# A change to a kernel

A Trainium2 kernel in raw Bass. Each change is traced through the code before it is run; then its result is given, and at the end why.

## The inputs

From the reference program:

~~~python
D_MODEL = 1024
BATCH = 1
SEQ = 512
DEPTH = 1
CHUNK = 64
Q_BLOCK = 128
HEAD_DIM = 64
N_DIFF_HEADS = 4
N_SB_HEADS = 8
DIFF_WIDTH = N_DIFF_HEADS * 2 * HEAD_DIM
SB_WIDTH = N_SB_HEADS * HEAD_DIM
MIX_WIDTH = DIFF_WIDTH + SB_WIDTH
IN_WIDTH = 3 * MIX_WIDTH
D_FF = 4 * D_MODEL
ROPE_THETA = 10000.0
NORM_EPS = 1e-6
N_MOD = 6
DEPTH_2 = 2
N_MIXERS = 2
EXPAND = 2
D_INNER = EXPAND * D_MODEL
CONV_WIDTH = 31
CONV_IN_PROJ = 3 * D_INNER
RET_HEADS = 4
RET_QK_DIM = D_MODEL // RET_HEADS
RET_V_DIM = D_INNER // RET_HEADS
RET_IN_PROJ = 2 * RET_HEADS * RET_QK_DIM + 2 * D_INNER
CHUNK_2 = 128
ROPE_BASE = 10000.0
EPS = 1e-6
N_CONV_LAYERS = (DEPTH_2 + 1) // 2
N_RET_LAYERS = DEPTH_2 // 2
_first_inputs = second_inputs
_narrow_inputs = second_inputs
M_HEADS = 8
M_DQK = 64
M_DV = 128
M_QK = M_HEADS * M_DQK
M_V = M_HEADS * M_DV
M_CONV = 4
S_HEADDIM = 64
S_INNER = D_MODEL
S_HEADS = S_INNER // S_HEADDIM
S_GROUPS = 4
S_STATE = 128
S_CONV = 4
D_FF_3 = 2752
FFN_CONV = 3
def setup_inputs(seed=0):
    out = dict(first_inputs(seed))
    for name, value in second_inputs(seed + 1).items():
        if name != "x":
            out[name + "_2"] = value
    for name, value in third_inputs(seed + 2).items():
        if name != "x":
            out[name + "_3"] = value
    return out
def setup_inputs(seed=0):
    import zlib
    import numpy as np
    out = dict(_drawn_inputs(seed))
    spreads = {}
    factors = {'mix_norm_g': 3.235, 'lambda_q1': 5.858, 'lambda_k2': 8.0, 'diff_subln_g': 4.43}
    for name, (base, spread) in spreads.items():
        noise = np.random.default_rng([zlib.crc32(name.encode()), seed]).standard_normal(out[name].shape)
        drawn = base * np.exp(spread * noise) if base else spread * noise
        out[name] = __import__('jax').numpy.asarray(drawn.astype(out[name].dtype))
    for name, factor in factors.items():
        out[name] = (out[name] * factor).astype(out[name].dtype)
    return out
~~~

## The kernel

This version passes the check below. Parts that the changes do not touch are left out, as marked.

~~~python
import math
from contextlib import ExitStack, contextmanager
import concourse.bass as bass
import numpy as np
from concourse import mybir
F32 = mybir.dt.float32
F32R = mybir.dt.float32r
I32 = mybir.dt.int32
ALU = mybir.AluOpType
ACT = mybir.ActivationFunctionType
AX_X = mybir.AxisListType.X
ds = bass.ds
P = 128
S = 512
NB = S // P
D = 1024
KC = D // P
TW = 256
# ... lines 19 to 71 left out
    for _ in range(3):
# ... lines 73 to 81 left out
def col(st, name, c, rows=P):
# ... lines 83 to 85 left out
def sems(nc, ctx, prefix, names):
    taken = {s.num for s in FINISHED}
    made = []
    for n in names.split():
        s = ctx.enter_context(nc.semaphore(f"{prefix}_{n}"))
        while s.num in taken:
            s = ctx.enter_context(nc.semaphore(f"{prefix}_{n}_instead_of_{s.num}"))
        made.append(s)
    CURRENT.extend(made)
    SEMS_OF.setdefault(id(ctx), []).extend(made)
    return made
class Part:
    def __init__(self, ctx):
        self.ctx, self.programs, self.inner = ctx, {}, []
# ... lines 100 to 109 left out
def meeting(nc, name):
    ctx = ExitStack()
    met, = sems(nc, ctx, name, "met")
    part = Part(ctx)
    def meet(e):
        e.drain().then_inc(met, 1)
        e.wait_ge(met, 3)
    def follow(e):
        e.wait_ge(met, 3)
    part.tensor(meet)
    part.scalar(meet)
    part.vector(meet)
    part.follow = follow
    return part
def zeroing(steps, passed=None):
    part = Part(ExitStack())
    done = [s for step in steps if isinstance(step, Part) for s in SEMS_OF.get(id(step.ctx), [])]
    @part.sync
    def _(sp):
        if passed:
            sp.wait_ge(*passed)
        for s in done:
            sp.sem_clear(s)
# ... lines 133 to 137 left out
    for n, part in enumerate(parts):
        before = meeting(nc, f"{name}{n}")
# ... lines 140 to 148 left out
        def _(sp):
            for s in FINISHED:
                sp.sem_clear(s)
        for part in parts:
# ... lines 153 to 156 left out
    for part in parts:
# ... lines 158 to 161 left out
def load_parts(nc, st, t):
    ctx = ExitStack()
# ... lines 164 to 170 left out
    moves, r, st.col0 = [], 0, {}
# ... lines 172 to 174 left out
        st.col0[name] = r
# ... lines 176 to 211 left out
    part, behind_norm, beside_weights, columns, lam_part = (Part(c) for c in (ctx, *(ExitStack() for _ in range(4))))
    part.c_act = c_act
    part.first_turned = turned, 1
    @part.sync
    def _(sp):
        sp.dma_start(xt, t["x"][0].rearrange("(b p) n -> p b n", p=P)).then_inc(x_in, 16)
# ... lines 218 to 233 left out
    def _(act):
        for dst, src in other_moves[AT_ONCE:AT_ONCE + BEHIND_NORM]:
            act.dma_start(dst, src).then_inc(rows_in, 16)
# ... lines 237 to 247 left out
        for half in range(2):
# ... lines 249 to 252 left out
    def _(act):
        act.wait_ge(lam_done, 1)
        act.activation(st.small[:, 2:4], st.small[:, 0:2], ACT.Exp).then_inc(lam_done, 1)
    @part.gpsimd
    def _(pool):
        pool.memset(rows.rearrange("p s n -> p (s n)"), 0.0).then_inc(cleared, 1)
    @part.tensor
    def _(pe):
        pe.wait_ge(squares_in, 16)
        pe.wait_ge(x_in, 16)
        for c in range(KC):
            if c >= 4:
                pe.wait_ge(x_out, c - 3)
            for b in range(NB):
                mm = pe.transpose(st.PS[:, c % 4, b * P:(b + 1) * P], xt[:, b, c * P:(c + 1) * P], st.ident)
            mm.then_inc(xt_turned, 1)
        pe.wait_ge(first_rows_in, 16 * len(first_moves))
        pe.transpose(st.PS[:, 7, 0:P], rows[:, 0, :], st.ident).then_inc(turned, 1)
    @part.vector
    def _(dve):
        for e, c in st.eps.items():
            ins = dve.memset(c, e)
        ins.then_inc(params_out, 1)
    @columns.tensor
    def _(pe):
        pe.wait_ge(rows_in, 16 * len(other_moves))
        for s in range(1, 8):
            mm = pe.transpose(st.PS[:, 4 + (s - 1) // 4, (s - 1) % 4 * P:(s - 1) % 4 * P + used[s]],
                              rows[0:used[s], s, :], st.ident[0:used[s], 0:used[s]])
        mm.then_inc(turned, 1)
    @columns.scalar
    def _(act):
        act.wait_ge(turned, 2)
        act.activation(st.params[:, P:5 * P], st.PS[:, 4, :], ACT.Copy)
        act.activation(st.params[:, 5 * P:n_rows], st.PS[:, 5, 0:tail_rows], ACT.Copy).then_inc(params_out, 1)
# ... lines 288 to 302 left out
    part.eps_in = params_out, 1
    return part, behind_norm, beside_weights, columns, lam_part
def modulation_parts(nc, st, t, c_act, first_turned, norm_sum):
    ctx = ExitStack()
# ... lines 307 to 309 left out
    landed = sems(nc, ctx, "ada", " ".join(f"landed{s}" for s in range(N)))
    free = sems(nc, ctx, "ada", " ".join(f"free{s}" for s in range(N)))
    asked, added, by_pe, later_added, later_summed = sems(
# ... lines 313 to 321 left out
    part, rest, later_v = (Part(c) for c in (ctx, ExitStack(), ExitStack()))
# ... lines 323 to 328 left out
    def _(sp):
        for n in range(first):
            load(sp, SLOT(n % N), n % N, n // N, n * TW)
        sp.wait_ge(free[0], rounds + 1)
# ... lines 333 to 339 left out
    def _(pool):
        for s in range(N):
            pool.nop().then_inc(free[s], 1)
# ... lines 343 to 377 left out
    def _(dve):
        dve.wait_ge(c_act, 1)
        for k, n in enumerate(by_dve):
            dve.wait_ge(landed[n % N], 16 * (n // N) + 16)
            accumulate(dve, SLOT(n % N), sums[:, 2 * k, :], sums[:, 2 * k + 1, :])
            dve.drain().then_inc(added, 1)
            dve.sem_inc(free[n % N], 1)
# ... lines 385 to 392 left out
    def _(dve):
        dve.wait_ge(*first_turned)
        dve.tensor_copy(st.params[:, 0:P], st.PS[:, 7, 0:P])
        dve.wait_ge(by_pe, 1)
        dve.drain()
        bias_and_gain(dve, 0, 2 * KC, 0, "mix_norm_g")
    @later_v.vector
    def _(dve):
        dve.drain()
        with dve.Fori(0, later // N) as i:
            for s in range(N):
                dve.wait_ge(landed[s], i * 16 + 16 * (rounds + 1))
                even = later_sums[:, ds(i * N + s, 1), :]
                accumulate(dve, LATER_SLOT(s)[:, :, :], even.rearrange("p a n -> p (a n)"), odd_sum)
                dve.drain().then_inc(free[s], 1)
                dve.tensor_tensor(even.rearrange("p a n -> p (a n)"), even.rearrange("p a n -> p (a n)"), odd_sum, ALU.add)
                dve.drain().then_inc(later_added, 1)
# ... lines 410 to 412 left out
        def _(pe):
            pe.wait_ge(later_added, n1)
            for n in range(n0, n1):
                for b in range(2):
                    mm = pe.matmul(st.PS[:, 6, 2 * (first + n) + b:2 * (first + n) + b + 1],
                                   later_sums[:, n, b * P:(b + 1) * P], st.ones[:, 0:1], start=True, stop=True)
            mm.then_inc(later_summed, 1)
# ... lines 420 to 424 left out
    def _(dve):
        dve.wait_ge(later_summed, len(later_pe))
        bias_and_gain(dve, 2 * KC, 6 * KC, 1, "ffn_norm_g")
    part.second_slot_free = second_slot_free
    first_slot_read = free[0], rounds + 1 + later // N
    return part, rest, load_later, later_v, later_pe, later_end, first_slot_read
def norm_part(nc, st, name, src, width, eps, gain, shift=None, out=None, split=None, centre=False,
              silu=False, times=None, tmp=None, scratch=None, src_ready=None, banks=(4, 5), banks_free=None):
    ctx = ExitStack()
    n = len(src)
    squared, added, rstd_in, scaled = sems(nc, ctx, name, "squared added rstd scaled")
    total, centred = sems(nc, ctx, name, "total centred") if centre else [None, None]
    silued, timed = sems(nc, ctx, name, "silued timed") if silu else [None] * 2
    hi_in, lo_in = sems(nc, ctx, name, "hi lo") if split else [None, None]
    scratch = st.spare[:, 0:6, :] if scratch is None else scratch
# ... lines 440 to 445 left out
    part = Part(ctx)
    part.out_ready = lambda c: (scaled, c + 1)
    part.ready = lambda k: (lo_in, k + 1)
    @part.tensor
    def _(pe):
        if banks_free:
            pe.wait_ge(*banks_free())
        if centre:
            for c in range(n):
                pe.wait_ge(*src_ready(c))
# ... lines 456 to 461 left out
    def _(act):
        act.drain()
        for c in range(n):
            if centre:
                act.wait_ge(centred, c + 1)
            elif src_ready:
                act.wait_ge(*src_ready(c))
# ... lines 469 to 475 left out
        def hi(c):
            if times:
                act.wait_ge(timed, c + 1)
            if shift and not silu and not out:
                act.activation(split[0][c], y[c], ACT.Identity, bias=shift[c]).then_inc(hi_in, 1)
            else:
                act.activation(split[0][c], y[c], ACT.Copy).then_inc(hi_in, 1)
        LAG = 3 if silu else 0
        for c in range(n + LAG):
            if c < n and (silu or split or shift_after):
                act.wait_ge(scaled, c + 1)
                if silu:
                    act.activation(y[c], y[c], ACT.Silu, bias=shift[c]).then_inc(silued, 1)
# ... lines 489 to 494 left out
    def _(dve):
# ... lines 496 to 504 left out
        def lo(c):
            dve.wait_ge(hi_in, c + 1)
            dve.scalar_tensor_tensor(split[1][c], y[c], shift[c] if b_folded else 0.0,
                                     split[0][c].bitcast(F32), ALU.add, ALU.subtract).then_inc(lo_in, 1)
        MULT, LO = 2, (5 if times else 3)
        dve.drain()
        for c in range(n + LO):
            if c < n:
                dve.scalar_tensor_tensor(y[c], src[c], gain[c], rstd, ALU.mult, ALU.mult).then_inc(scaled, 1)
# ... lines 514 to 519 left out
def first_norm_parts(nc, st, src, eps, gain, shift, hi, lo, tmp, scratch, eps_in):
    ctx = ExitStack()
    squared, added, rstd_in, scaled, hi_in, lo_in = sems(nc, ctx, "n1", "squared added rstd scaled hi lo")
    sums, apply = Part(ctx), Part(ExitStack())
    SUMSQ, rstd = st.PS[:, 5, :], scratch[:, 5, :]
    def norm_sum(pe, c):
        pe.wait_ge(squared, c + 1)
        pe.matmul(SUMSQ, st.ones, scratch[:, c % 4, :], start=(c == 0), stop=(c == KC - 1)).then_inc(added, 1)
    @sums.scalar
    def _(act):
        act.drain()
        for c in range(KC):
            if c >= 4:
                act.wait_ge(added, c - 3)
            act.activation(scratch[:, c % 4, :], src[c], ACT.Square).then_inc(squared, 1)
# ... lines 535 to 538 left out
        act.activation(rstd, scratch[:, 0, :], ACT.Exp, scale=-0.5).then_inc(rstd_in, 1)
    @apply.scalar
    def _(act):
        for c in range(KC):
            act.wait_ge(scaled, c + 1)
            act.activation(hi[c], tmp[c], ACT.Identity, bias=shift[c]).then_inc(hi_in, 1)
    @apply.vector
    def _(dve):
        def low(c):
            dve.wait_ge(hi_in, c + 1)
# ... lines 549 to 552 left out
        for c in range(KC + 2):
            if c < KC:
                dve.scalar_tensor_tensor(tmp[c], src[c], gain[c], rstd, ALU.mult, ALU.mult).then_inc(scaled, 1)
# ... lines 556 to 558 left out
class EarlyNorm:
    def __init__(self, nc, st, name, src_seg, eps, gain, split, shift=None, inner=None, scratch=19):
        self.nc, self.st, self.src, self.eps, self.gain, self.split = nc, st, src_seg, eps, gain, split
        self.shift, self.inner = shift, inner
        self.ctx = ExitStack()
        (self.raw_hi, self.raw_lo, self.squared, self.added, self.total, self.rstd_in, self.made, self.hi_in,
         self.lo_in) = sems(
# ... lines 566 to 568 left out
        if inner:
            self.mixed, self.gained, self.rescaled = sems(nc, self.ctx, name, "mixed gained rescaled")
        A = st.A
# ... lines 572 to 581 left out
        src_seg.after = self.after_tile
        self.part = Part(self.ctx)
# ... lines 584 to 593 left out
    def scalar(self, act):
        st, X = self.st, self.st.X
        def squares(c):
            act.wait_ge(*self.src.result_ready(c))
# ... lines 598 to 605 left out
        def raw(c):
            act.activation(self.RH[c], X[:, c, :], ACT.Copy, scale=self.gain[c]).then_inc(self.raw_hi, 1)
# ... lines 608 to 627 left out
        for c in range(8):
            act.wait_ge(self.made, c + 1)
            y = st.PS[:, 4 + c % 2, :]
            if self.shift:
                act.activation(self.split[0][c], y, ACT.Identity, bias=self.shift[c]).then_inc(self.hi_in, 1)
            else:
                act.activation(self.split[0][c], y, ACT.Copy).then_inc(self.hi_in, 1)
        for c in range(8 * bool(self.inner)):
            act.activation(X[:, c, :], X[:, c, :], ACT.Copy, scale=self.inner[3][c]).then_inc(self.gained, 1)
    def raw_low(self, dve, c):
        dve.wait_ge(self.raw_hi, c + 1)
        dve.scalar_tensor_tensor(self.RL[c], self.st.X[:, c, :], self.gain[c], self.RH[c].bitcast(F32),
# ... lines 640 to 651 left out
    def vector(self, dve):
        st, X = self.st, self.st.X
# ... lines 654 to 656 left out
        if self.inner:
# ... lines 658 to 662 left out
            dve.scalar_tensor_tensor(self.acc[0], self.sq[1][0], self.eps, self.sums[0],
                                     ALU.mult, ALU.add).then_inc(self.mixed, 1)
        dve.wait_ge(self.rstd_in, 1)
        def low(c):
            dve.wait_ge(self.hi_in, c + 1)
            dve.scalar_tensor_tensor(self.split[1][c], st.PS[:, 4 + c % 2, :], self.shift[c] if self.shift else 0.0,
                                     self.split[0][c].bitcast(F32), ALU.add, ALU.subtract).then_inc(self.lo_in, 1)
        for c in range(9):
# ... lines 671 to 673 left out
            if c < 8:
                dve.scalar_tensor_tensor(st.PS[:, 4 + c % 2, :], X[:, c, :], self.gain[c], self.rstd,
# ... lines 676 to 694 left out
    def take(self, dve, acc):
        st = self.st
# ... lines 697 to 703 left out
            dve.drain()
            parts = v[:, 0:4].rearrange("p (b n) -> p b n", n=2)
            dve.tensor_tensor(v[:, 4:6], parts[:, :, 0], parts[:, :, 1], ALU.add)
            dve.drain()
            for b in range(2):
                dve.tensor_scalar(self.first[:, b, :], self.first[:, b, :], v[:, 4 + b:5 + b], None, ALU.add)
# ... lines 710 to 716 stand in the diff
        self.added, self.total, self.centred, self.squared, self.summed, self.rstd_in, self.scaled, self.hi_in, \
            self.lo_in = sems(nc, self.ctx, name, "added total centred squared summed rstd scaled hi lo")
# ... lines 719 to 725 stand in the diff
        self.TOTAL, self.SUMSQ = st.PS[:, 4, :], st.PS[:, 5, :]
        src_seg.after = self.after_tile
        self.part = Part(self.ctx)
        self.part.scalar(self.scalar)
        self.part.vector(self.vector)
        self.part.tensor(self.tensor)
    def ready(self, k):
        return self.lo_in, k + 1
    def after_tile(self, dve, i, p):
        X = self.st.X
        for c in (4 * i + 2 * p, 4 * i + 2 * p + 1):
# ... lines 737 to 739 left out
            if self.pre:
                dve.wait_ge(self.gained, c + 1)
                dve.tensor_tensor(self.own[0], self.own[0], self.own[c], ALU.add)
            dve.tensor_tensor(self.acc, X[:, 0, :] if c == 1 else self.acc, X[:, c, :],
                              ALU.add).then_inc(self.added, 1)
    def tensor(self, pe):
        X, ones = self.st.X, self.st.ones
        pe.wait_ge(self.added, 5)
        pe.matmul(self.TOTAL, ones, self.acc, start=True, stop=False)
        for c in (6, 7):
            pe.wait_ge(*((self.gained, c + 1) if self.pre else self.src.result_ready(c)))
            mm = pe.matmul(self.TOTAL, ones, X[:, c, :], start=False, stop=(c == 7))
        mm.then_inc(self.total, 1)
        if self.pre:
            for n, k in enumerate((0, 6, 7)):
                pe.matmul(self.SUMSQ, ones, self.own[k], start=(n == 0), stop=False)
        for c in range(KC):
            pe.wait_ge(self.squared, c + 1)
            pe.matmul(self.SUMSQ, ones, self.sq[c % 4], start=(c == 0 and not self.pre),
                      stop=(c == KC - 1)).then_inc(self.summed, 1)
    def scalar(self, act):
        st, X = self.st, self.st.X
        act.drain()
        for c in range(KC if self.pre else 0):
            act.wait_ge(*self.src.result_ready(c))
            if 3 <= c < 6:
                act.wait_ge(self.added, c - 2)
            act.activation(self.own[c], X[:, c, :], ACT.Square, scale=self.weight)
            act.drain()
            act.activation(X[:, c, :], X[:, c, :], ACT.Copy, scale=self.pre[0][c]).then_inc(self.gained, 1)
        for c in range(KC):
            act.wait_ge(self.centred, c + 1)
            if c >= 4:
                act.wait_ge(self.summed, c - 3)
            act.activation(self.sq[c % 4], X[:, c, :], ACT.Square).then_inc(self.squared, 1)
        act.wait_ge(self.summed, KC)
# ... lines 776 to 781 stand in the diff
        for c in range(KC):
            act.wait_ge(self.lo_in, c + 1)
            act.activation(X[:, c, :], X[:, c, :], ACT.Identity, bias=self.bias[c])
    def vector(self, dve):
        X = self.st.X
        dve.wait_ge(self.total, 1)
        dve.tensor_scalar(self.mean, self.TOTAL, 1.0 / D, None, ALU.mult)
        dve.drain()
        for c in range(KC):
            dve.tensor_tensor(X[:, c, :], X[:, c, :], self.mean, ALU.subtract).then_inc(self.centred, 1)
        dve.wait_ge(self.rstd_in, 1)
        dve.drain()
        def low(c):
            dve.wait_ge(self.hi_in, c + 1)
            dve.scalar_tensor_tensor(self.split[1][c], X[:, c, :], self.bias[c], self.split[0][c].bitcast(F32),
                                     ALU.add, ALU.subtract).then_inc(self.lo_in, 1)
        for c in range(KC + 2):
# ... lines 799 to 805 stand in the diff
    dve.drain()
    dve.tensor_tensor(st.vec[:, :, 1], columns, st.vec[:, :, 0].bitcast(F32), ALU.subtract)
def split_part(nc, st, name, src, hi, lo):
    ctx = ExitStack()
    made, hi_in, lo_in = sems(nc, ctx, name, "made hi lo")
    part = Part(ctx)
    part.ready = lambda k: (lo_in, k + 1)
    @part.scalar
    def _(act):
        act.wait_ge(made, 1)
        for c in range(len(src)):
            act.activation(hi[c], src[c], ACT.Copy).then_inc(hi_in, 1)
    @part.vector
    def _(dve):
        dve.drain().then_inc(made, 1)
        for c in range(len(src)):
            dve.wait_ge(hi_in, c + 1)
            dve.tensor_tensor(lo[c], src[c], hi[c].bitcast(F32), ALU.subtract).then_inc(lo_in, 1)
    return part
class Phase:
    def __init__(self, col0, act=None, dve=None, order=None, takes=None, more=None, act_more=None, halves=None):
        self.col0, self.act, self.dve, self.more, self.act_more = col0, act, dve, more, act_more
        self.halves = halves
        self.order = order or ("act+dve" if act and dve else "act" if act else "dve")
        self.takes = takes
        self.stages = self.order in ("act+dve", "dve+act", "gate")
class Seg:
    def __init__(self, w, rhs, rounds, phases, stride=2 * TW, mode="features", row0=0, rows=D, width=TW, ready=None):
        self.w, self.rhs, self.rounds, self.phases, self.mode = w, rhs, rounds, phases, mode
        self.row0, self.rows, self.stride, self.width, self.ready = row0, rows, stride, width, ready
        self.k_order = None
        self.made_by = self.beside = self.beside_load = self.after = self.early = None
        for p, ph in enumerate(phases):
            if ph.order == "act+dve" and ph.takes is None:
                ph.takes = p
# ... lines 841 to 849 left out
    def result_ready(self, chunk):
        if self.made_by is not None:
# ... lines 852 to 866 left out
def seg_tiles(eng, seg, peel=False):
# ... lines 868 to 872 left out
    peel = peel or seg.early is not None
# ... lines 874 to 884 left out
def weights_part(nc, st, name, steps):
    ctx = ExitStack()
    landed = sems(nc, ctx, name, "landed0 landed1")
    freed = sems(nc, ctx, name, "acc_free0 acc_free1")
    split_done, multiplied, staged, posted, taken, asked, made, rounded = sems(
# ... lines 890 to 911 left out
        before = sum((g.base + q) % 2 == slot for q in range(p))
# ... lines 913 to 921 left out
    part = Part(ctx)
    part.inner = [g for g in steps if isinstance(g, Part)]
# ... lines 924 to 1040 left out
    def _(act):
        for s in range(SLOTS):
            act.nop().then_inc(freed[s], 1)
        def round_stage(g, ph, i, p):
            act.wait_ge(made, g.made_at(i, p))
            act.activation(ph.halves[0][:, ds(i * 4 + 2 * p, 2), :], st.stage[:, p, :, :],
                           ACT.Copy).then_inc(rounded, 1)
# ... lines 1048 to 1076 left out
def to_chunks(st, c0, func=ACT.Copy, scale=1.0, step=4):
# ... lines 1078 to 1093 left out
def add_to_x(st, gate=None, x_scale=1.0):
# ... lines 1095 to 1106 left out
def rope_parts(nc, st, t, tables_free, groups=((0, 4, 1), (5, 2, 6), (3, 7))):
    ctx = ExitStack()
    tables_in, rotated, by_sin, done = sems(nc, ctx, "rope", "tables_in rotated by_sin done")
# ... lines 1110 to 1116 left out
    def _(sp):
        sp.wait_ge(*tables_free)
        sp.dma_start(st.spare[:, 0:2, :], t["rope"]).then_inc(tables_in, 16)
    def group(chunks_of):
        part = Part(ExitStack())
        @part.tensor
        def _(pe):
            for c in chunks_of:
                n = ORDER.index(c)
                if BANK[n] in BANK[:n]:
                    pe.wait_ge(by_sin, max(k for k in range(n) if BANK[k] == BANK[n]) + 1)
                pe.matmul(ROTATED(c), st.sq["rot"], st.A[:, c, :], start=True, stop=True).then_inc(rotated, 1)
        @part.vector
        def _(dve):
            dve.wait_ge(tables_in, 16)
            for c in chunks_of:
                dve.wait_ge(rotated, ORDER.index(c) + 1)
                dve.tensor_tensor(SINED(c), ROTATED(c), sin, ALU.mult).then_inc(by_sin, 1)
                dve.tensor_tensor(st.A[:, c, :], st.A[:, c, :], cos, ALU.mult)
            dve.drain()
            for c in chunks_of:
                dve.tensor_tensor(st.A[:, c, :], st.A[:, c, :], SINED(c), ALU.add).then_inc(done, 1)
            dve.drain()
        return part
    return tables, [group(g) for g in groups], lambda h: (done, max(ORDER.index(h), ORDER.index(4 + h)) + 1)
def attention_part(nc, st, rope_done, hi, lo):
    ctx = ExitStack()
    (scored, maxed, exped, weighted, turned, wt_copied, summed, squared, ss_in, rstd_in, head_out) = sems(
        nc, ctx, "diff", "scored maxed exped weighted turned wt_copied summed squared ss rstd head_out")
    z_in, logged, sp_in, joined, suffixed, a_in, pv_done, pair_out, opened, hi_in, lo_in = sems(
# ... lines 1147 to 1149 left out
    last = DH * NB
# ... lines 1151 to 1159 left out
    Z, L, SP, AW = flat(st.PS[:, 0:3, :]), flat(st.spare[:, 1:4, :]), flat(st.spare[:, 4:7, :]), flat(st.spare[:, 7:10, :])
# ... lines 1161 to 1167 left out
    part = Part(ctx)
    part.ready = lambda k: (lo_in, SPLIT.index(k) + 1)
    part.k_order = SPLIT
    part.first_head_done = head_out, 1
    @part.tensor
    def _(pe):
# ... lines 1174 to 1183 left out
        def turn(n):
# ... lines 1185 to 1192 left out
            mm.then_inc(turned, 1)
# ... lines 1194 to 1203 left out
        def square_sum(h):
            pe.wait_ge(squared, h + 1)
            pe.wait_ge(wt_copied, min(NB * h + NB + 1, last))
            pe.matmul(TURNED, st.ones, SQ, start=True, stop=True).then_inc(ss_in, 1)
        def logits(h, blocks):
            c, half = h // 2, slice(64 * (h % 2), 64 * (h % 2) + 64)
# ... lines 1210 to 1247 left out
        def values(h):
            c, half = h // 2, slice(64 * (h % 2), 64 * (h % 2) + 64)
# ... lines 1250 to 1435 left out
    def _(pool):
        for h in range(SH - 1):
            pool.wait_ge(sp_in, later_of(h))
            if h:
                pool.wait_ge(suffixed, first_of(h - 1))
            pool.tensor_tensor(JOINED, area(SP, 1, 2), area(SP, 2), ALU.add)
            pool.drain()
            pool.tensor_tensor(JOINED[:, P:2 * P], JOINED[:, P:2 * P], area(SP, 3), ALU.add).then_inc(joined, 1)
    return part
def rotary_parts(nc, st, t, memory_free, chunk_ready):
    ctx = ExitStack()
# ... lines 1447 to 1452 left out
    def _(sp):
        sp.wait_ge(*memory_free)
        sp.dma_start(posi, t["positions_2"].to_broadcast([P, S])).then_inc(pos_in, 16)
    @sines.scalar
    def _(act):
        act.wait_ge(angled, 1)
        act.activation(sin, ang, ACT.Sin)
        act.activation(half_sin, ang, ACT.Sin, scale=0.5).then_inc(sine, 1)
# ... lines 1461 to 1470 left out
        for part in TWO_PI:
# ... lines 1472 to 1494 left out
def retention_part(nc, st, t):
    ctx = ExitStack()
    decay_in, scored, decayed, pv_done, copied, squared, added, ss_in, rstd_in, normed = sems(
# ... lines 1498 to 1503 left out
    part, release = Part(ctx), Part(ExitStack())
    @part.sync
    def _(sp):
        sp.dma_start(st.spare[:, 0:4, :], t["decay"]).then_inc(decay_in, 16)
# ... lines 1508 to 1591 left out
    def _(pe):
        pe.wait_ge(decayed, NB * RET_HEADS)
        pe.wait_ge(copied, NB * RET_HEADS)
    @release.scalar
    def _(act):
        act.wait_ge(normed, NB * RET_HEADS)
# ... lines 1598 to 1606 left out
def gates_parts(nc, st, rows_ready):
    ctx = ExitStack()
    biased, logged, scanned, turned, m_ready, floor_in = sems(nc, ctx, "gates", "biased logged scanned turned m floor")
    hs = slice(0, M_HEADS)
    g_i, g_f, t1, t2, F, negM, floor, one = (st.A[hs, c, :] for c in range(24, 32))
    part, rest = Part(ctx), Part(ExitStack())
# ... lines 1613 to 1643 left out
    def _(act):
        act.preload_act_table_set(EXP_AND_LOG)
        act.wait_ge(biased, 1)
        act.activation(t1, g_f, ACT.Abs)
        act.drain()
        act.activation(t1, t1, ACT.Exp, scale=-1.0)
        act.drain()
        act.activation(t1, t1, ACT.Ln, bias=1.0).then_inc(logged, 1)
        act.wait_ge(m_ready, 1)
        act.activation(floor, t2, ACT.Exp, scale=-1.0).then_inc(floor_in, 1)
    @rest.tensor
    def _(pe):
        pe.wait_ge(scanned, 1)
        pe.wait_ge(floor_in, 1)
        for n, rows in enumerate((g_i, floor)):
            for b in range(NB):
                at = (n * NB + b) * M_HEADS
                mm = pe.transpose(st.PS[:, 6, at:at + M_HEADS], rows[:, b * P:(b + 1) * P], st.ident[hs, hs])
        mm.then_inc(turned, 1)
    return part, rest
def mlstm_part(nc, st):
    ctx = ExitStack()
    (scored, spread, exped, weighted, pv_done, kept, squared, measured, rstd_in, scaled, turned, head_out) = sems(
        nc, ctx, "ml", "scored spread exped weighted pv kept squared measured rstd scaled turned head_out")
# ... lines 1668 to 1679 left out
    part = Part(ctx)
    @part.tensor
    def _(pe):
        def score(h, b):
            c, half = h // 2, slice(64 * (h % 2), 64 * (h % 2) + 64)
# ... lines 1685 to 1705 left out
        def turn(h):
            pe.wait_ge(scaled, h + 1)
# ... lines 1708 to 1711 left out
            mm.then_inc(turned, 1)
# ... lines 1713 to 1726 left out
    def _(act):
# ... lines 1728 to 1740 left out
        def out(h):
            act.wait_ge(turned, h + 1)
# ... lines 1743 to 1745 left out
        for h in range(M_HEADS):
            for b in range(NB):
# ... lines 1748 to 1750 left out
                act.activation(W(h, b)[:, at(b)], st.PS[:, 2 + h % 2, at(b)], ACT.Exp,
                               bias=st.cols[:, 16 * b + h:16 * b + h + 1]).then_inc(exped, 1)
# ... lines 1753 to 1763 left out
    def _(dve):
# ... lines 1765 to 1778 left out
        def scale(h):
# ... lines 1780 to 1783 left out
            ins.then_inc(scaled, 1)
# ... lines 1785 to 1817 left out
def steps_parts(nc, st, rows_ready):
    ctx = ExitStack()
    biased, logged, rate_in, dt_in, summed, ended, decayed, turned, free, cols_in = sems(
# ... lines 1821 to 1823 left out
    part, rest = Part(ctx), Part(ExitStack())
# ... lines 1825 to 1852 left out
    def _(dve):
        dve.wait_ge(turned, 1)
        dve.tensor_scalar(st.cols[:, 0:64], st.PS[:, 6, 0:64], -1.0, None, ALU.mult)
        dve.tensor_copy(st.cols[:, 64:128], st.PS[:, 6, 64:128])
        dve.tensor_copy(st.spare[:, 9, 64:192], st.PS[:, 6, 128:256])
        dve.drain().then_inc(cols_in, 1)
    @part.scalar
    def _(act):
# ... lines 1861 to 1868 left out
        act.activation(t1, t1, ACT.Ln, bias=1.0).then_inc(logged, 1)
# ... lines 1870 to 1875 left out
    def _(pe):
        pe.wait_ge(dt_in, 1)
        pe.wait_ge(summed, 1)
        pe.wait_ge(decayed, 1)
        for n, rows in enumerate((total, dt, grown, left)):
            for b in range(NB):
                mm = pe.transpose(st.PS[:, 6, 64 * n + 16 * b:64 * n + 16 * b + 16], rows[:, b * P:(b + 1) * P],
                                  st.ident[hs, hs])
        mm.then_inc(turned, 1)
    return part, rest
def mamba_inputs_part(nc, st, name, first, x_ready, banks_free):
    ctx = ExitStack()
    turned, scaled = sems(nc, ctx, name, "turned scaled")
    XT = st.A[:, 0:8, :].rearrange("p (b c) n -> p b (c n)", b=NB)
    dt = st.cols[:, 64:128].rearrange("p (b h) -> p b h", b=NB)
    part = Part(ctx)
    part.done = (scaled, 4)
    @part.tensor
    def _(pe):
        pe.wait_ge(*banks_free)
        for c in range(first, first + 4):
            pe.wait_ge(*x_ready(c))
            for b in range(NB):
                mm = pe.transpose(st.PS[:, 4 + c % 4, b * P:(b + 1) * P], st.A[:, 16 + c, b * P:(b + 1) * P], st.ident)
            mm.then_inc(turned, 1)
    @part.vector
    def _(dve):
        for c in range(first, first + 4):
            dve.wait_ge(turned, c - first + 1)
            dve.tensor_tensor(XT[:, :, c * P:(c + 1) * P].rearrange("p b (r n) -> p b r n", r=2),
                              st.PS[:, 4 + c % 4, :].rearrange("p (b r n) -> p b r n", b=NB, r=2),
                              dt[:, :, 2 * c:2 * c + 2].unsqueeze(3).to_broadcast([P, NB, 2, 64]),
                              ALU.mult).then_inc(scaled, 1)
    return part
def mamba_parts(nc, st, b_ready, x_done):
    ctx = ExitStack()
    (bt_in, bt_kept, end_in, dec_in, cb_in, kept, xd_in, s_in, state_in, spread, exped, weighted, pv_done, crossed,
     joined, turned, out_in) = sems(
# ... lines 1914 to 1930 left out
    turn, front, part = Part(ExitStack()), Part(ExitStack()), Part(ctx)
# ... lines 1932 to 1943 left out
    def _(pe):
        pe.wait_ge(*x_done)
        for g in range(S_GROUPS):
            pe.wait_ge(*b_ready(g))
        for b in range(NC):
            for g in range(S_GROUPS):
                mm = pe.transpose(st.PS[:, 4 + b, g * P:(g + 1) * P], st.A[:, 24 + g, b * P:(b + 1) * P], st.ident)
            mm.then_inc(bt_in, 1)
        pe.matmul(st.PS[:, 7, 0:64], st.ident[:, P - 1:P].to_broadcast([P, P]), st.spare[:, 9, 64:128],
                  start=True, stop=True).then_inc(end_in, 1)
    @turn.scalar
    def _(act):
        for b in range(NC):
            act.wait_ge(bt_in, b + 1)
            act.activation(BT[b], st.PS[:, 4 + b, :], ACT.Copy).then_inc(bt_kept, 1)
        act.wait_ge(end_in, 1)
        act.activation(st.spare[:, 9, 192:256], st.PS[:, 7, 0:64], ACT.Copy).then_inc(dec_in, 1)
    @front.gpsimd
    def _(pool):
        pool.wait_ge(*x_done)
        for b in range(NC):
            if b == 2:
                pool.wait_ge(s_in, 1)
            pool.tensor_tensor(heads_of(XD[b]), heads_of(XT[:, b, :]),
                               left[:, b, :].unsqueeze(2).to_broadcast([P, S_HEADS, 64]), ALU.mult).then_inc(xd_in, 1)
    @front.tensor
    def _(pe):
        state(pe, 0)
    @part.tensor
    def _(pe):
# ... lines 1974 to 2001 left out
        def back(c):
# ... lines 2003 to 2007 left out
            mm.then_inc(turned, 1)
# ... lines 2009 to 2037 left out
    def _(act):
        act.wait_ge(s_in, 1)
        act.activation(STATE[0], S_NEW, ACT.Copy).then_inc(state_in, 1)
        for h in range(S_HEADS):
# ... lines 2042 to 2044 left out
            for q in range(NB):
                ins = act.activation(W(h)[:, q * P:(q + 1) * P], st.PS[:, h % 2, q * P:(q + 1) * P], ACT.Exp,
                                     bias=st.cols[:, 16 * q + h:16 * q + h + 1])
            ins.then_inc(exped, 1)
    @part.vector
    def _(dve):
# ... lines 2051 to 2079 left out
        def skip(c):
            dve.wait_ge(turned, c + 1)
# ... lines 2082 to 2103 left out
def group_norm_parts(nc, st, src, gain, hi, lo, src_ready):
    ctx = ExitStack()
    squared, ss_in, rstd_in, scaled, hi_in, done = sems(nc, ctx, "gn", "squared ss rstd scaled hi done")
    SQ = lambda c: st.spare[:, 8 + c, :]
    squares, part = Part(ctx), Part(ExitStack())
    part.ready = lambda k: (done, k + 1)
    @squares.scalar
    def _(act):
        for c in range(8):
            act.wait_ge(*src_ready(c))
            act.activation(SQ(c), src[c], ACT.Square).then_inc(squared, 1)
    @part.tensor
    def _(pe):
        pe.wait_ge(squared, 8)
        for g in range(S_GROUPS):
            pe.matmul(st.PS[:, 4 + g, :], st.ones, SQ(2 * g), start=True, stop=False)
            pe.matmul(st.PS[:, 4 + g, :], st.ones, SQ(2 * g + 1), start=False, stop=True).then_inc(ss_in, 1)
    @part.scalar
    def _(act):
        act.preload_act_table_set(EXP_AND_LOG)
        for g in range(S_GROUPS):
            act.wait_ge(ss_in, g + 1)
            act.activation(SQ(2 * g), st.PS[:, 4 + g, :], ACT.Ln, bias=st.eps_col(1e-6), scale=1.0 / (2 * P))
            act.drain()
            act.activation(SQ(2 * g), SQ(2 * g), ACT.Exp, scale=-0.5).then_inc(rstd_in, 1)
        for c in range(8):
            act.wait_ge(scaled, c + 1)
            act.activation(hi[c], src[c], ACT.Copy).then_inc(hi_in, 1)
    @part.vector
    def _(dve):
        dve.drain()
        for c in range(8 + 3):
            if c < 8:
                dve.wait_ge(rstd_in, c // 2 + 1)
                dve.scalar_tensor_tensor(src[c], src[c], gain[c], SQ(c // 2 * 2),
                                         ALU.mult, ALU.mult).then_inc(scaled, 1)
            if c >= 3:
# ... lines 2141 to 2176 stand in the diff
        for b, m in enumerate(rows):
            w = weight(taps - 1 - back, b, m)
            if back == 0:
                ins = e.tensor_scalar(out[0:m, b, :], acc[0:m, b, :], w, None, ALU.mult)
            else:
                ins = e.scalar_tensor_tensor(out[0:m, b, back:S], acc[0:m, b, 0:S - back], w,
# ... lines 2183 to 2186 left out
def param(st, name, c, m=P):
    return st.params[0:m, ds(c + st.col0[name], 1)]
def conv_tiles(st, w, rhs, n, col0, dst, name, bias, taps, first=0):
# ... lines 2190 to 2192 left out
    def act(e, acc, i, p):
        for b in range(2):
            x = st.A[:, ds(i * 4 + (dst + 2 * p + b), 1), :]
            ins = e.activation(x, x, ACT.Silu, bias=param(st, bias, i * 4 + (2 * p + b + first)))
        return ins
    return tiles(w, rhs, n, col0, act=act, dve=dve, order="dve+act")
def conv_module_steps(nc, st, w, rhs, rescale):
    ctx = ExitStack()
    products, half_in, begun, gate_free, pool_done, going, summed = sems(
        nc, ctx, "dw", "products half_in begun gate_free pool_done going summed")
    pad = CONV_K - 1
    U = st.spare[:, 0:3, :].rearrange("p c n -> p (c n)")[:, 0:2 * (S + 32)].rearrange("p (b n) -> p b n", b=2)
    gate = st.spare[:, 3:5, :]
    sums = st.PS[:, 4:8, :]
    halfway = st.spare[:, 5:7, :]
    wts = st.spare[:, 9, 0:2 * CONV_K].rearrange("p (k b) -> p k b", b=2)
    pool_sum = st.spare[:, 10:12, :]
    PROD = (pool_sum, gate, st.spare[:, 12:14, :], st.spare[:, 14:16, :], st.extra[:, :, :], st.A[:, 14:16, :])
# ... lines 2211 to 2222 left out
    def act_products(e, i, p):
        e.wait_ge(half_in, i * 2 + (p // 3 + 1))
        for n in range(2):
            for b in range(2):
# ... lines 2227 to 2229 left out
                e.activation(sums[:, 2 * (k % 2) + b, :], U[:, b, k:k + S], ACT.Identity,
                             bias=param(st, "conv_dw_b_2", i * 4 + (2 * (p // 3) + b)) if n == 0 else 0.0,
                             scale=wts[:, k, b:b + 1]).then_inc(begun, 1)
        for k in range(BESIDE):
            for b in range(2):
                ins = e.activation(PROD[k][:, b, :], U[:, b, k:k + S], ACT.Copy, scale=wts[:, k, b:b + 1])
# ... lines 2236 to 2242 left out
    def add_products(e, i, p):
# ... lines 2244 to 2248 left out
        pair = i * 2 + (p // 3 - 1)
        for half in (p % 3,) if not isinstance(i, int) or i < 4 else (0, 1):
            if half == 0:
                e.wait_ge(products, pair + 1)
                e.sem_inc(going, 1)
            for k in range(1, BESIDE // 2) if half == 0 else range(BESIDE // 2, BESIDE):
# ... lines 2255 to 2288 left out
def gated_ffn_steps(nc, st, t, H, B, first_ready):
# ... lines 2290 to 2292 left out
    def pair(g, j0, rounds, width, ready):
# ... lines 2294 to 2338 left out
def program(nc, t, out, stop=None):
    ctx = ExitStack()
    st = Store()
# ... lines 2342 to 2345 left out
    with ctx:
        base = -(-nc.sbuf_base // 32) * 32
        st.Bh, st.Bl = sb("Bh", [P, KC, S], F32R), sb("Bl", [P, KC, S], F32R)
        st.spare = nc.alloc_sbuf_tensor_at("spare", [P, 2 * KC, S], F32, offset=base)
        assert nc.sbuf_base >= base + 2 * KC * S * 4
        st.X = sb("X", [P, KC, S])
        early = -(-nc.sbuf_base // 32) * 32
        st.A = sb("A", [P, 32, S])
        st.early = nc.alloc_sbuf_tensor_at("early", [P, 2 * KC, S], F32R, offset=early)
        assert nc.sbuf_base == early + 32 * S * 4
        st.raw = sb("raw", [P, 8, S])
        st.Wh, st.Wl = sb("Wh", [P, SLOTS, KC, TW], F32R), sb("Wl", [P, SLOTS, KC, TW], F32R)
        st.Hh, st.Hl = sb("Hh", [P, KC, S], F32R), sb("Hl", [P, KC, S], F32R)
        st.params = sb("params", [P, 8 * P])
        st.squares = sb("squares", [P, len(CONST_SQ), P])
        st.round_sq = sb("round_sq", [P, 3, P], F32R)
        st.ident_r, st.causal_neg_r, st.strict_neg_r = (st.round_sq[:, k, :] for k in range(3))
        st.small = sb("small", [P, 16])
        st.cols = sb("cols", [P, 128])
        mod = sb("mod", [P, 64])
        st.heads = sb("heads", [16, 8])
        st.skip = sb("skip", [P, 8])
        st.inv_freq = sb("inv_freq", [P, 1])
        misc = sb("misc", [P, 8])
        st.extra = sb("extra", [P, 2, S])
        st.vec = sb("vec", [P, KC, 2], F32R)
        st.vec_sum = sb("vec_sum", [P, 8])
        st.gain_3_4 = sb("gain_3_4", [P, 2 * KC])
        st.PS = ctx.enter_context(nc.psum_tensor("PS", [P, 8, S], F32))
        st.mod, st.gain = mod[:, 0:48], mod[:, 48:64]
        st.neg_lam, st.subln = misc[:, 0:1], misc[:, 1:2]
        st.eps = {1e-6: misc[:, 2:3], 1e-5: misc[:, 3:4], 1e-5 * 1e-6: misc[:, 4:5]}
        st.eps_col = lambda e: st.eps[e]
        st.sq = {n: st.squares[:, k, :] for k, n in enumerate(CONST_SQ)}
        st.ident, st.ones = st.sq["ident"], st.sq["ones"]
        st.raw_slot = lambda s: st.raw[:, 4 * s:4 * s + 4, :].rearrange("p c (h n) -> p (c h) n", h=2)
        st.stage = st.A[:, 28:32, :].rearrange("p (s b) n -> p s b n", s=2)
        A = lambda a, n: chunks(st.A, a, n)
        X = chunks(st.X, 0, KC)
        H, B = (st.Hh, st.Hl), (st.Bh, st.Bl)
        halves = lambda pair: (chunks(pair[0], 0, KC), chunks(pair[1], 0, KC))
        both = (chunks(st.Hh, 0, 8) + chunks(st.Bh, 0, 8), chunks(st.Hl, 0, 8) + chunks(st.Bl, 0, 8))
        pcols = lambda name, n, first=0: [col(st, name, first + c) for c in range(n)]
# ... lines 2389 to 2418 left out
            def _(dve):
                vector_halves(st, dve, st.mod[:, 24:32])
                a, b = (st.col0[name] for name in ("final_norm_g", "conv_norm_2"))
                dve.tensor_tensor(st.gain_3_4[:, 0:KC], st.params[:, a:a + KC], st.params[:, b:b + KC], ALU.mult)
                dve.tensor_scalar(st.gain_3_4[:, KC:2 * KC], st.params[:, a:a + KC], D ** -0.5, None, ALU.mult)
# ... lines 2424 to 2426 left out
        def second_steps(attention, done):
            w_out = tiles(t["w_out"][0], H, 4, 0, dve=add_to_x(st, st.mod[:, 16:24]), ready=attention.ready)
            w_out.k_order = attention.k_order
            norm2 = EarlyNorm(nc, st, "n2", w_out, 1e-6, gcols(1), halves(H), shift=mcols(3))
            ffn = []
# ... lines 2432 to 2442 left out
            def rescale(pool):
                pool.wait_ge(norm4.rstd_in, 3)
                for c in range(KC):
                    pool.wait_ge(norm4.gained, c + 1)
                    pool.tensor_tensor(st.X[:, c, :], st.X[:, c, :], rstd3, ALU.mult).then_inc(norm4.rescaled, 1)
# ... lines 2448 to 2453 left out
            norm5 = norm_part(nc, st, "n5", A(0, 16), D_INNER, 1e-6, pcols("conv_ln_g_2", 16),
                              pcols("conv_ln_b_2", 16), centre=True, silu=True, times=A(16, 16),
                              split=both, scratch=st.spare[:, 10:16, :], src_ready=conv_in.chunk_ready,
# ... lines 2457 to 2479 left out
        at_gb = at_ga + D
        def rows_to(c, n):
            def act(e, acc, i, p):
                return e.activation(st.A[0:n, c, :], acc[0:n, 0, :], ACT.Copy)
            return act
        def third_steps():
# ... lines 2486 to 2503 left out
            gate1 = tiles(rw, H, 4, 4096 + D, act=gate, dve=to_a)
            second = split_part(nc, st, "rs", A(8, 8), *halves(H))
            out0 = tiles(ro, B, 4, 0, dve=add_to_x(st), ready=gate0.result_ready)
            out1 = tiles(ro, H, 4, 0, row0=D, dve=add_to_x(st), ready=second.ready)
            norm7_8 = CentredNorm(nc, st, "n78", out1, 1e-5, pcols("in_ln_g_3", 8), pcols("in_ln_b_3", 8), halves(H),
                                  pre=(pcols("final_norm_2", 8), 1e-6))
# ... lines 2510 to 2518 left out
        def fourth_steps():
# ... lines 2520 to 2528 left out
            keys, queries = ([conv_tiles(st, w3, H, 1, at_xbc + D + (2 * k + n) * TW, 24 + 4 * k + 2 * n, "sc",
# ... lines 2530 to 2534 left out
            return [
# ... lines 2536 to 2538 left out
                tiles(t["p_a_3"][0], B, 4, 0, dve=gated, ready=o.result_ready),
# ... lines 2540 to 2543 left out
        def fifth_steps():
# ... lines 2545 to 2549 left out
                e.drain()
                return e.tensor_tensor(s, s, st.A[:, ds(i * 4 + (8 + 2 * p), 2), :], ALU.add)
            z = tiles(w3, H, 4, at_z, act=staged_copy(st, ACT.Silu), dve=times_y)
            gb = [tiles(w3, H, 2, at_gb + 2 * n * TW, act=to_chunks(st, 4 * n, ACT.Sigmoid)) for n in range(2)]
            y_squares, y_norm = group_norm_parts(nc, st, A(16, 8), pcols("s_norm_g_3", 8), *halves(B), src_ready=z.result_ready)
            p_b = tiles(t["p_b_3"][0], B, 4, 0, dve=on_stage(st, merge), halves=H, ready=y_norm.ready)
# ... lines 2556 to 2567 stand in the diff
        steps += more[:-1] + [zeroing([attention, *more[:-3]])] + more[-1:] + third_steps()
        stage(nc, *start, weights_part(nc, st, "w1", steps))
        if stop != "w1":
            stage(nc, weights_part(nc, st, "w2", fourth_steps() + fifth_steps()))
def kernel(**inputs):
    import concourse.bacc as bacc
    from concourse.bass_utils import run_bass_kernel_spmd
# ... lines 2575 to 2580 left out
    out = nc.dram_tensor("out", (1, S, D), F32, kind="ExternalOutput").ap()
# ... lines 2582 to 2584 left out
~~~

## The check

Each version is built for the chip and then run in the instruction-level simulator with its race detector on. The run must end, and the outputs must be finite and agree with the reference within bounds. A version can fail by a data race, a semaphore race, a deadlock, NaN or inf, wrong values, a read of memory that it has not written, or a refusal by the build. The simulator fills memory that was never written with NaN and refuses most reads of bytes that still belong to an earlier tile. The race detector takes semaphore waits and drains, with what follows from them, as order. Queue order serves between TensorE's matmuls and transposes, except in the row-tile case below; on another engine it does not order a compute instruction's write after an earlier compute instruction's read, whatever the distance. It also counts as data races, when nothing orders them, two engines on one PSUM bank and 32-partition quadrant, reads included; two matmuls from different row tiles of one tiling mode into one bank and quadrant; and two Pool instructions in which different Q7 cores both read or both write the same 16 partitions, the cores being counted from each operand's start partition. A wait on an engine's compute instruction covers its earlier compute instructions. Most reads of SBUF or PSUM bytes last written under another tensor's name are refused, padding included.

## Change 1, to the kernel above

~~~diff
--- before.py
+++ after.py
@@ -710,7 +710,7 @@
         dve.drain().then_inc(self.made, 1)
         return self.first
 class CentredNorm:
-    def __init__(self, nc, st, name, src_seg, eps, gain, bias, split, pre=None):
+    def __init__(self, nc, st, name, src_seg, eps, gain, bias, split=None, pre=None, scratch=None):
         self.st, self.src, self.gain, self.bias, self.split, self.pre = st, src_seg, gain, bias, split, pre
         self.eps = eps * pre[1] if pre else eps
         self.ctx = ExitStack()
@@ -719,7 +719,8 @@
         if pre:
             self.gained, = sems(nc, self.ctx, name, "gained")
             self.weight = eps ** 0.5
-        spare = lambda k: st.spare[:, k, :]
+        scratch = st.spare if scratch is None else scratch
+        spare = lambda k: scratch[:, k, :]
         self.acc, self.mean, self.rstd = spare(0), spare(1), spare(2)
         self.sq = [spare(3 + k) for k in range(4)]
         self.own = [spare(7), spare(9), spare(8), spare(9), spare(8), spare(9), spare(10), spare(11)]
@@ -776,6 +777,11 @@
         act.activation(self.sq[0], self.SUMSQ, ACT.Ln, bias=st.eps_col(self.eps), scale=1.0 / D)
         act.drain()
         act.activation(self.rstd, self.sq[0], ACT.Exp, scale=-0.5).then_inc(self.rstd_in, 1)
+        if not self.split:
+            for c in range(KC):
+                act.wait_ge(self.scaled, c + 1)
+                act.activation(X[:, c, :], X[:, c, :], ACT.Identity, bias=self.bias[c]).then_inc(self.hi_in, 1)
+            return
         for c in range(KC):
             act.wait_ge(self.scaled, c + 1)
             act.activation(self.split[0][c], X[:, c, :], ACT.Identity, bias=self.bias[c]).then_inc(self.hi_in, 1)
@@ -799,7 +805,7 @@
             if c < KC:
                 dve.scalar_tensor_tensor(X[:, c, :], X[:, c, :], self.gain[c], self.rstd,
                                          ALU.mult, ALU.mult).then_inc(self.scaled, 1)
-            if c >= 2:
+            if c >= 2 and self.split:
                 low(c - 2)
 def vector_halves(st, dve, columns):
     dve.tensor_copy(st.vec[:, :, 0], columns)
@@ -2141,36 +2147,44 @@
                 dve.wait_ge(hi_in, min(c - 1, 8))
                 dve.tensor_tensor(lo[c - 3], src[c - 3], hi[c - 3].bitcast(F32), ALU.subtract).then_inc(done, 1)
     return squares, part
-def store_part(nc, st, out):
+def store_part(nc, st, out, chunk_done):
     ctx = ExitStack()
-    turned, copied, stored = sems(nc, ctx, "out", "turned copied stored")
+    turned, half_copied, vector_copied, scalar_copied, stored = sems(
+        nc, ctx, "out", "turned half_copied vector_copied scalar_copied stored")
     Y = st.A[:, 0:8, :].rearrange("p (b c) n -> p b (c n)", b=NB)
+    half = lambda h: slice(4 * P * h, 4 * P * h + 4 * P)
     part = Part(ctx)
     @part.tensor
     def _(pe):
-        for b in range(NB):
-            for c in range(KC):
+        for c in range(KC):
+            pe.wait_ge(*chunk_done(c))
+            for b in range(NB):
                 mm = pe.transpose(st.PS[:, 2 * b + c // 4, (c % 4) * P:(c % 4 + 1) * P],
                                   st.X[:, c, b * P:(b + 1) * P], st.ident)
             mm.then_inc(turned, 1)
+    @part.vector
+    def _(dve):
+        dve.wait_ge(turned, 4)
+        for b in range(NB):
+            dve.tensor_copy(Y[:, b, half(0)], st.PS[:, 2 * b, :]).then_inc(half_copied, 1)
+        dve.wait_ge(turned, 8)
+        for b in range(2, NB):
+            dve.tensor_copy(Y[:, b, half(1)], st.PS[:, 2 * b + 1, :]).then_inc(vector_copied, 1)
     @part.scalar
     def _(act):
-        for b in range(0, NB, 2):
-            act.wait_ge(turned, b + 1)
-            act.activation(Y[:, b, :].rearrange("p (c n) -> p c n", c=2), st.PS[:, 2 * b:2 * b + 2, :],
-                           ACT.Copy).then_inc(copied, 1)
-    @part.vector
-    def _(dve):
-        for b in range(1, NB, 2):
-            dve.wait_ge(turned, b + 1)
-            dve.tensor_copy(Y[:, b, :].rearrange("p (c n) -> p c n", c=2), st.PS[:, 2 * b:2 * b + 2, :]).then_inc(copied, 1)
+        act.wait_ge(turned, 8)
+        for b in range(2):
+            act.activation(Y[:, b, half(1)], st.PS[:, 2 * b + 1, :], ACT.Copy).then_inc(scalar_copied, 1)
     @part.sync
     def _(sp):
-        for pair in range(2):
-            sp.wait_ge(copied, 2 * pair + 2) if pair else sp.wait_ge(copied, NB)
-            sp.dma_start(out[0].rearrange("(b p) n -> p b n", p=P)[:, 2 * pair:2 * pair + 2, :],
-                         Y[:, 2 * pair:2 * pair + 2, :]).then_inc(stored, 16)
-        sp.wait_ge(stored, 32)
+        to = out[0].rearrange("(b p) n -> p b n", p=P)
+        sp.wait_ge(half_copied, NB)
+        sp.dma_start(to[:, :, half(0)], Y[:, :, half(0)]).then_inc(stored, 16)
+        sp.wait_ge(scalar_copied, 2)
+        sp.dma_start(to[:, 0:2, half(1)], Y[:, 0:2, half(1)]).then_inc(stored, 16)
+        sp.wait_ge(vector_copied, 2)
+        sp.dma_start(to[:, 2:4, half(1)], Y[:, 2:4, half(1)]).then_inc(stored, 16)
+        sp.wait_ge(stored, 48)
     return part
 def short_conv(st, e, out, acc, taps, weight, rows):
     for back in range(taps):
@@ -2556,12 +2570,12 @@
             w_out = tiles(t["w_out_3"][0], H, 4, 0, dve=add_to_x(st, x_scale=ALPHA), ready=p_b.result_ready)
             ln1 = CentredNorm(nc, st, "l1", w_out, 1e-5, pcols("ln1_g_3", 8), pcols("ln1_b_3", 8), halves(H))
             ffn = gated_ffn_steps(nc, st, t, H, B, ln1.ready)
-            ln2 = norm_part(nc, st, "l2", X, D, 1e-5, pcols("ln2_g_3", 8), pcols("ln2_b_3", 8),
-                            out=X, centre=True, src_ready=ffn[-1].result_ready)
+            ln2 = CentredNorm(nc, st, "l2", ffn[-1], 1e-5, pcols("ln2_g_3", 8), pcols("ln2_b_3", 8),
+                              scratch=st.A[:, 16:28, :])
             return [
                 z, y_squares, gb[0], y_norm, gb[1],
-                p_b, w_out, ln1.part, *ffn, ln2,
-                meeting(nc, "last"), store_part(nc, st, out)]
+                p_b, w_out, ln1.part, *ffn, ln2.part,
+                store_part(nc, st, out, lambda c: (ln2.hi_in, c + 1))]
         start, steps = first_steps()
         attention = steps[-1]
         more = second_steps(attention, [*start, *steps[:-1]])
~~~

### Trace

1. Hunks, in order.
 - `CentredNorm.__init__`: `split=None`, new `scratch=None`; `spare(k)` indexes `scratch[:, k, :]`, k up to 11.
 - `scalar`: without a split, eight in-place Identity activations on X, each `hi_in` +1, then `return`.
 - `vector`: `low` only with a split.
 - `store_part`: takes `chunk_done`; semaphores turned, half_copied, vector_copied, scalar_copied, stored; transposes chunk-outer into all eight banks; copies and DMAs re-cut by column half.
 - `fifth_steps`: `ln2` becomes a `CentredNorm` on `ffn[-1]` with scratch `st.A[:, 16:28, :]`; `meeting(nc, "last")` goes.

2. Scratch map. acc = A16, mean = A17, rstd = A18, sq = A19 to A22. `own` uses indices 7 to 11, so A23 to A27 exist in the 12-chunk slice, though with `pre` None nothing touches them. `st.stage` is A28 to A31, so no overlap. A is F32 like `spare`, so the matmuls with `ones` keep their dtype. Other callers get `st.spare`, as before. The eps is 1e-5, a key of `st.eps`.

3. First writes under the name A. acc is written at c == 1 from `X[:, 0, :]` and `X[:, c, :]`, so it does not read its own old bytes. mean is written by `tensor_scalar` from bank 4; sq by Square before the SUMSQ matmuls; rstd by Exp before VectorE waits on `rstd_in`. `st.early` aliases the same bytes, but each read is preceded by a write named A.

4. Could an FFN step still read A16 to A22 when the new norm writes there? acc is first written after the first tile pair of the last segment has been added to X. That tile's matmuls contract over every row of the segment's operand, so producers of that operand have been waited on. The writes of mean, sq and rstd follow `total`. The FFN body is left out, so its exact use of A is not visible; the printed dependencies put the operand's producers before acc.

5. `after_tile` on `ffn[-1]`. The old call used `ffn[-1].result_ready` over eight X chunks, so this is a Seg making X. For i in 0..1, p in 0..1, c covers 0..7. PE waits `added` 5 and then `result_ready(6)` and `result_ready(7)`. Five additions, c = 1..5, match that count; the guard that skips the others, the drain between additions and the peeling of the seg's loop are in left-out lines shared with `ln1`.

6. The norm chain. PE writes TOTAL in bank 4, `total` 1; VectorE reads bank 4, drains, subtracts the mean from X0..X7, `centred` 1..8. ScalarE squares chunk c after `centred` c+1; for c = 4 it waits `summed` 1 before overwriting A19, and for c = 7 it waits `summed` 4. PE adds into bank 5; after `summed` 8 ScalarE reads bank 5, writes A19, drains, writes A18, `rstd_in` 1. VectorE waits and drains, which covers its own earlier writes of X.

7. Does the in-place Identity collide with VectorE? For c = 0 VectorE writes X0, `scaled` 1; ScalarE waits 1, rewrites X0, `hi_in` 1. For c = 7 it waits 8 and makes `hi_in` 8. With `low` skipped VectorE never returns to X, and the `return` skips the `lo_in` loop that would have waited for ever. The Square reads of X precede the scaling through `summed` and `rstd_in`. The suspicion does not hold.

8. Final values. X is (x - mean) * gain * rstd plus bias, once. In the split path the bias is added into the half and later into X; here only the latter is needed. No value moves.

9. Transposes. For c = 0 PE waits `hi_in` 1 and writes columns 0..127 of banks 0, 2, 4, 6; c = 3 writes columns 384..511 there, `turned` 4. For c = 4 the banks are 1, 3, 5, 7; c = 7 gives `turned` 8. The increment sits in the c loop after four transposes; the Trainium skill's tensor-engine page says matmuls complete in program order, so an increment on the last covers all four.

10. Bank safety with the meeting gone. Bank 4 was last read by VectorE for mean, before `centred`, hence before `hi_in` 1. Bank 5 was read by ScalarE's Ln, before `rstd_in`, hence before `hi_in`. Weight accumulators read by VectorE precede `total`; ScalarE's own earlier PSUM reads precede its `hi_in` instruction. Thus PE's first write in banks 0 to 7 follows every reader in that chain.

11. Concurrent copies. VectorE after `turned` 4 reads banks 0, 2, 4, 6 while PE writes 1, 3, 5, 7. After `turned` 8 VectorE reads 5 and 7 (b = 2, 3) and ScalarE 1 and 3 (b = 0, 1). Should ScalarE start while VectorE is still on bank 6, the banks differ. The Trainium skill's PSUM page makes the collision unit bank and quadrant; none is shared.

12. Y = A0 to A7. Chunk 2b takes `half(0)` of block b, chunk 2b+1 `half(1)`; each copy is [128, 512] on both sides. Columns c*128 within 1024 land as c//4 half and c%4 slot, matching the banks. Earlier users of A0 to A7 on PE, ScalarE and VectorE precede the copies through `turned`, itself behind `hi_in`. Scratch A16 upward does not meet Y.

13. DMAs. The first needs `half_copied` 4, made by exactly four copies. The second needs `scalar_copied` 2, the third `vector_copied` 2; each has its own single producer, unlike the old shared `copied`. `stored` gets 3 * 16 = 48 and only the total is waited for. All 512 rows and 1024 columns are written once.

14. Semaphore count. Old: six for `l2`, one for the meeting, three for the store, 10. New: nine plus five, 14. The four extra draw on a pool whose total depends on left-out parts; no printed sum shows it exceeded. Unused `lo_in` has no waiter.

15. Weighing. No printed line shows a broken order, count or shape. The riskiest new access is PE's transpose into banks 4 and 5 without the meeting; `pe.wait_ge(*chunk_done(c))` on `hi_in` orders it after both readers. The left-out FFN use of A16 to A22 and the semaphore pool leave some doubt. The forecast is that the version passes.

Verdict before the run: it passes the check (chance of passing: 80 in 100).

### Result

The version passed the check. It also gave the right result on a Trainium2 chip.

## Why change 1 passed

A near version failed with a semaphore race:

~~~text
SemaphoreRace: SP (I-12285) waits for semaphore $178 out_halves_copied >= 4, which can be met by DVE (I-17930) (incremented it to 1), DVE (I-17931) (incremented it to 2), DVE (I-17932) (incremented it to 3), DVE (I-17933) (incremented it to 4) and also by DVE (I-17930) (incremented it to 1), DVE (I-17931) (incremented it to 2), Activation (I-16026) (incremented it to 5), Activation (I-16027) (incremented it to 6): on hardware the wait may pass after either.
~~~

From that version to this one:

~~~diff
--- before.py
+++ after.py
@@ -2150,5 +2150,6 @@
 def store_part(nc, st, out, chunk_done):
     ctx = ExitStack()
-    turned, halves_copied, vector_copied, stored = sems(nc, ctx, "out", "turned halves_copied vector_copied stored")
+    turned, half_copied, vector_copied, scalar_copied, stored = sems(
+        nc, ctx, "out", "turned half_copied vector_copied scalar_copied stored")
     Y = st.A[:, 0:8, :].rearrange("p (b c) n -> p b (c n)", b=NB)
     half = lambda h: slice(4 * P * h, 4 * P * h + 4 * P)
@@ -2166,5 +2167,5 @@
         dve.wait_ge(turned, 4)
         for b in range(NB):
-            dve.tensor_copy(Y[:, b, half(0)], st.PS[:, 2 * b, :]).then_inc(halves_copied, 1)
+            dve.tensor_copy(Y[:, b, half(0)], st.PS[:, 2 * b, :]).then_inc(half_copied, 1)
         dve.wait_ge(turned, 8)
         for b in range(2, NB):
@@ -2174,12 +2175,11 @@
         act.wait_ge(turned, 8)
         for b in range(2):
-            act.activation(Y[:, b, half(1)], st.PS[:, 2 * b + 1, :], ACT.Copy).then_inc(halves_copied, 1)
+            act.activation(Y[:, b, half(1)], st.PS[:, 2 * b + 1, :], ACT.Copy).then_inc(scalar_copied, 1)
     @part.sync
     def _(sp):
         to = out[0].rearrange("(b p) n -> p b n", p=P)
-        sp.wait_ge(halves_copied, NB)
-        sp.wait_ge(turned, 8)
+        sp.wait_ge(half_copied, NB)
         sp.dma_start(to[:, :, half(0)], Y[:, :, half(0)]).then_inc(stored, 16)
-        sp.wait_ge(halves_copied, NB + 2)
+        sp.wait_ge(scalar_copied, 2)
         sp.dma_start(to[:, 0:2, half(1)], Y[:, 0:2, half(1)]).then_inc(stored, 16)
         sp.wait_ge(vector_copied, 2)
~~~

The easiest place to break is the count that releases the first store. `sp.dma_start(to[:, :, half(0)], Y[:, :, half(0)])` reads the left half of all four blocks, all written by VectorE. `sp.wait_ge(half_copied, NB)` guards it, and in this version only VectorE's four left-half copies raise `half_copied`, so 4 can mean nothing else.

In the near version ScalarE's two right-half copies raised the same `halves_copied`. ScalarE waits only for `turned` 8, which PE raises without waiting for any copy. Two VectorE increments plus two from ScalarE therefore also make 4: the second set in the message. The store could then read blocks 2 and 3 of the left half before they were copied. `sp.wait_ge(turned, 8)` did not help, since it follows PE rather than VectorE. That the chip would then send stale columns was not run.

The rule comes from the message and the check: a wait must not be met by an increment that it did not count, unless that increment is ordered after the wait or after the increments that it counted. The older kernel shared `copied` between both engines safely, because its waits asked for 4 of 4 increments.

Removing the meeting is covered by `pe.wait_ge(*chunk_done(c))`: `hi_in` follows the reads of banks 4 and 5.

The trace in hindsight. Step 13 decided it, with "each has its own single producer"; step 10 closed the removed meeting. Step 3 is false on A16 to A22: "`st.early` aliases the same bytes". `st.early` has 2 * KC = 16 chunks from the start of A, so it covers A0 to A15; it overlaps Y in A0 to A7, which the copies write under the name A before the stores read it. Step 14's recount, 10 old semaphores and 14 new, holds. Steps 4 and 12 rested on left-out FFN lines, step 5 on the left-out guard in `after_tile`, and step 14 on an unseen total. The pass settles those doubts for the simulator, and the build found semaphores enough.

To carry over. When a store is split into pieces with separate waits, check for each wait below the full total whether increments from another engine's copies can make up the same count.
